# A change to a kernel

A Trainium2 kernel in raw Bass. Each change is traced through the code before it is run; then its result is given, and at the end why.

## The inputs

From the reference program:

~~~python
D_MODEL = 1024
BATCH = 1
SEQ = 512
DEPTH = 2
GRID_W = 64
CTX_LEN = 256
N_EVEN = (DEPTH + 1) // 2
N_ODD = DEPTH // 2
EPS = 1e-6
ML_HEADS = 4
ML_DK = 64
ML_DV = 128
ML_CHUNK = 64
SC_WIDTH = D_MODEL // 2
CONV_K = 3
HYB_SIZES = (ML_HEADS * ML_DK, ML_HEADS * ML_DK, ML_HEADS * ML_DV, ML_HEADS * ML_DV, 4 * ML_HEADS, SC_WIDTH, SC_WIDTH, SC_WIDTH)
HYB_IN = sum(HYB_SIZES)
HYB_OUT = ML_HEADS * ML_DV + SC_WIDTH
ATT_HEADS = 16
KV_HEADS = 4
HEAD_DIM = 64
ATT_IN = (ATT_HEADS + 2 * KV_HEADS) * HEAD_DIM
Q_BLOCK = 128
ROPE_THETA = 10000.0
MLP_HIDDEN = 4 * D_MODEL
DEPTH_2 = 1
CHUNK = 64
N_MEM = 256
SB_HEADS = 8
SB_HEAD_DIM = 64
SB_WIDTH = SB_HEADS * SB_HEAD_DIM
SB_BLOCK = 128
CONV_CH = 256
CONV_WIDTH = 31
SSM_CH = 256
SSM_GROUP = 16
SSM_GROUPS = SSM_CH // SSM_GROUP
SSM_STATE = 64
MIX_WIDTH = SB_WIDTH + CONV_CH + SSM_CH
IN_PROJ = 3 * SB_WIDTH + 2 * CONV_CH + SSM_CH
XA_HEADS = 4
XA_HEAD_DIM = D_MODEL // XA_HEADS
XA_WIDTH = XA_HEADS * XA_HEAD_DIM
def setup_inputs(seed=0):
    out = dict(first_inputs(seed))
    for name, value in second_inputs(seed + 1).items():
        if name != "x":
            out[name + "_2"] = value
    return out
def setup_inputs(seed=0):
    import zlib
    import numpy as np
    out = dict(_drawn_inputs(seed))
    spreads = {}
    factors = {'mlstm_norm_g': 6.261,
     'q_norm_g': 8.0,
     'k_norm_g': 8.0,
     'norm_mix_g_2': 6.666,
     'sb_q_norm_g_2': 8.0,
     'sb_k_norm_g_2': 8.0,
     'conv_dw_b_2': 7.826,
     'conv_ln_g_2': 8.0,
     'conv_ln_b_2': 8.0,
     'ssm_lam_re_2': 8.0,
     'ssm_lam_im_2': 3.111,
     'ssm_log_dt_2': 4.075,
     'ssm_b_re_2': 4.426,
     'ssm_b_im_2': 4.128,
     'ssm_c_re_2': 4.698,
     'ssm_c_im_2': 4.089,
     'branch_norm_g_2': 7.237,
     'norm_xa_g_2': 8.0,
     'norm_mem_g_2': 8.0,
     'xa_q_norm_g_2': 8.0,
     'xa_k_norm_g_2': 8.0,
     'norm_ffn_g_2': 8.0}
    for name, (base, spread) in spreads.items():
        noise = np.random.default_rng([zlib.crc32(name.encode()), seed]).standard_normal(out[name].shape)
        drawn = base * np.exp(spread * noise) if base else spread * noise
        out[name] = __import__('jax').numpy.asarray(drawn.astype(out[name].dtype))
    for name, factor in factors.items():
        out[name] = (out[name] * factor).astype(out[name].dtype)
    return out
~~~

## The kernel

This version passes the check below. Parts that the changes do not touch are left out, as marked.

~~~python
from contextlib import ExitStack
import numpy as np
import concourse.bass as bass
from concourse import mybir
F32 = mybir.dt.float32
F32R = mybir.dt.float32r
ALU = mybir.AluOpType
ACT = mybir.ActivationFunctionType
AX = mybir.AxisListType
P = 128
D = 1024
KC = D // P
NCTX = 256
NX = 512
NT = NCTX + NX
EPS = 1e-6
# ... lines 17 to 21 left out
ATT_HEADS, KV_HEADS, HEAD_DIM = 16, 4, 64
# ... lines 23 to 25 left out
RING = 4
# ... lines 27 to 30 left out
ADA_CHUNKS = 48
ADA_FIRST = 16
ADA_PE = 8
C_ONE, C_ID, C_ROT, C_BLK, C_MF, C_MB, C_TRI, C_NEG, C_MS = range(9)
N_CONST = 9
def column_numbers(spec):
    at, numbers = 0, {}
    for name, n in spec:
        numbers[name] = at
        at += n
    numbers["total"] = at
    return numbers
PC = column_numbers([("ada_b", 96), ("n1g", 16), ("n2g", 16), ("conv_w", 12), ("mn_g", 4), ("gate_b", 4),
# ... lines 44 to 49 stand in the diff
    p += [("q0", "A")] * 2 + [("k0", "A")] * 2 + [("v0", "W")] * 4 + [("o0", "A")] * 4
    p += [("gc0", "A"), ("u0", "V"), ("gb0", "A")] * 4 + [("gate0", "V")]
# ... lines 52 to 61 left out
PLAN = _plan()
def first(kind, nth=0):
    at = [i for i, (k, _) in enumerate(PLAN) if k == kind]
    return at[nth]
T_OUT1 = first("out1")
# ... lines 67 to 69 left out
def block_program(nc, wstream, adastream, xin, mem, cvec, pcols, consts, ropes, ssm_b, ssm_c, small, out):
    stack = ExitStack()
    with stack:
        sems = {}
        def S(name):
            if name not in sems:
                sems[name] = stack.enter_context(nc.semaphore(name))
            return sems[name]
        base = nc.sbuf_base + (-nc.sbuf_base) % 64
        at = [base]
        def sb(name, shape, dt=F32, offset=None):
            size = 4 * int(np.prod(shape[1:]))
            if offset is None:
                offset = at[0]
                at[0] += size + (-size) % 32
            assert offset + size <= nc.sbuf_usable_end, (name, offset, size)
            return nc.alloc_sbuf_tensor_at(name, shape, dt, offset=offset)
        X = sb("X", [P, KC, NT])
        ha_at = at[0]
        HA = sb("HA", [P, 4, 2, NT], F32R)
        hb_at = at[0]
        HB = sb("HB", [P, 4, 2, NT], F32R)
        RAW = sb("RAW", [P, RAW_RING, TILE])
# ... lines 93 to 98 stand in the diff
        MOD = sb("MOD", [P, 2, ADA_CHUNKS, 2])
        MODQ = sb("MODQ", [P, 24])
        CV = sb("CV", [P, KC, 2])
        CVE = sb("CVE", [P, KC, 2])
        AT = sb("AT", [P, KC, 2])
        AS = sb("AS", [P, 6, 2, ML_HEADS])
        prm_at = at[0]
        at[0] += 24 * KC * 4
        ZERO = sb("ZERO", [P, 2])
        EPSC = sb("EPSC", [P, 2])
        LNC = sb("LNC", [P, 2])
        arena = at[0]
# ... lines 111 to 121 left out
        PS = nc.alloc_psum_tensor("PS", [P, 8, 512], F32)
        def const(i, rows=P, cols=P):
            return CST[0:rows, i, 0:cols]
        def pc(col, n=1, rows=P):
            return PCT[0:rows, col:col + n]
        def H(k):
            return (HA if k < 4 else HB)[:, k % 4]
# ... lines 129 to 139 left out
        for _, who in PLAN:
# ... lines 141 to 151 left out
        MB = sb("MB", [P, 2, 2, 512], offset=hb_at)
        EM = sb("EM", [P, 2, 2, 512], offset=hb_at + 8192)
        DT = sb("DT", [P, 4, 512], offset=hb_at + 16384)
# ... lines 155 to 157 left out
        NUM = sb("NUM", [P, 2, 512], offset=arena + 67840)
        CS = sb("CS", [P, 2, NX], offset=ada_at)
# ... lines 160 to 181 stand in the diff
        HSPLIT += [(QH[:, c, :], QL[:, c, :]) for c in range(8)]
        ROPED = [sum(x[4] for x in HJOBS[:j]) for j in range(len(HJOBS) + 1)]
        SLOTS = 11
        SMALL = sb("SMALL", [P, 1536], offset=ada_at)
        PRM = sb("PRM", [P, 24, KC], offset=prm_at)
        KM = sb("KM", [P, KC, NCTX], offset=arena)
# ... lines 188 to 198 left out
        CH = sb("CH", [P, 2, NX + 32], offset=arena + 49152)
# ... lines 200 to 227 left out
        def prm(i, c=None):
            return PRM[:, i, :] if c is None else PRM[:, i, c:c + 1]
# ... lines 230 to 260 left out
        UNITS = [unit_steps(u) for u in range(2 * ML_HEADS)]
# ... lines 262 to 264 left out
        for u in range(len(UNITS)):
            more = u + 1 < len(UNITS)
# ... lines 267 to 275 left out
        def _(sp):
            def load(dst, src, name):
                sp.dma_start(dst, src).then_inc(S(name), 16)
            def ada(i, q=0, stride=0):
                if not isinstance(q, int) or i >= ADA_FIRST + ADA_RING:
                    sp.wait_ge(S("ada_done"), 2 * stride * q + 2 * (i - ADA_PE - ADA_RING + 1))
                load(ADA[:, i % ADA_RING, :], adastream[q * stride + i], f"ada_in{i % ADA_RING}")
            def weights(t, q=0):
                if t >= RAW_RING or not isinstance(q, int):
                    sp.wait_ge(S("w_lo"), q * 16 + t - RAW_RING + 1)
# ... lines 286 to 309 left out
            sp.wait_ge(S("ada_done"), 2 * (2 * ADA_CHUNKS - ADA_PE))
            load(CS[:, :, :], ropes, "ropes_in")
            def stretch(t, end):
                if (end - t) // 16 > 0:
                    with sp.Fori(0, (end - t) // 16) as q:
                        for j in range(16):
                            weights(t + j, q)
# ... lines 317 to 327 stand in the diff
            load(X[:, :, 0:NCTX], ssm_b, "b_in")
            stretch(T_U2 + 8, T_OUT2 + RING)
            sp.wait_ge(S("tile_done"), T_OUT2)
            load(CC[:, :, :, :], ssm_c, "c2_in")
            stretch(T_OUT2 + RING, LAST_TILE)
            for m in range(KC):
                sp.wait_ge(S("x_new"), of_norm("2c", "x_new", m + 1))
                sp.dma_start(out[:, m, :], X[:, m, NCTX:NT]).then_inc(S("out_done"), 16)
            sp.wait_ge(S("out_done"), 16 * KC)
        @block.gpsimd
        def _(pool):
            def low(t, q=0):
                pool.wait_ge(S("w_hi"), q * 4 + t + 1)
                pool.tensor_tensor(HL[:, t % RING, 1, :], RAW[:, t % RAW_RING, :],
                                   HL[:, t % RING, 0, :].bitcast(F32), ALU.subtract).then_inc(S("w_lo"), 1)
# ... lines 343 to 348 left out
                for j in range(t, end):
                    low(j)
# ... lines 351 to 358 stand in the diff
                linked[0] += 1
                ins.then_inc(S("pool_link"), 1)
# ... lines 361 to 367 stand in the diff
            pool.tensor_copy(prm(R_W7C), prm(R_COS))
            link(pool.tensor_copy(prm(R_W7S), prm(R_SIN)))
            wide = 1
            while wide < P:
                wc = prm(R_W7C).unsqueeze(2).to_broadcast([P, KC, wide])
                ws = prm(R_W7S).unsqueeze(2).to_broadcast([P, KC, wide])
# ... lines 374 to 391 left out
            for c in range(KC):
# ... lines 393 to 405 left out
                tt(im, im, PTM[:, :], ALU.subtract).then_inc(S("turned"), 1)
# ... lines 407 to 409 left out
        def _(pe):
# ... lines 411 to 445 left out
            def gemm_pair(t, regions, src, q=0, nk=KC, ready=None):
                pe.wait_ge(S("w_lo"), q * per["T"] + t + 2)
                banks_free(t, q)
                banks_free(t + 1, q)
                for k in range(nk):
                    ready(k)
                    a = src(k)
                    for tt in (t, t + 1):
                        for wp, ap in ((0, 0), (0, 1), (1, 0)):
                            for r in regions:
                                lo, hi = REG[r]
                                mm = pe.matmul(bank(tt % 2, r), HL[:, tt % RING, wp, k * P:(k + 1) * P], a[:, ap, lo:hi],
                                               start=(k == 0 and (wp, ap) == (0, 0)),
                                               stop=(k == nk - 1 and (wp, ap) == (1, 0)))
                        if k == nk - 1:
                            mm.then_inc(S("tile_done"), 1)
# ... lines 462 to 485 left out
            def norm_ready(n):
                def ready(k):
# ... lines 488 to 491 left out
            def mlp(layer, t0, regions):
                nid = f"{layer}b"
                def quarter(q):
# ... lines 495 to 497 left out
                    for j in range(8):
                        def ready(k):
# ... lines 500 to 505 left out
            def mlstm():
# ... lines 507 to 541 left out
                for u, steps in enumerate(UNITS):
# ... lines 543 to 546 left out
                    for i, (b, d, lo, hi, _) in enumerate(steps):
# ... lines 548 to 557 left out
                        pe.matmul(den, const(C_ONE), w, start=opens, stop=ends).then_inc(S("summed"), 1)
                        if u % 2 and d == 1 and b + 2 < 6:
                            scores(u, b + 2)
                        for at_, what in ((0, 0), (1, 1), (4, "sum"), (8, 2), (9, 3)):
                            if in_unit(u, at_) != i:
# ... lines 563 to 565 left out
                                    square_sum(u - 1)
                            elif u + 1 < len(UNITS):
# ... lines 568 to 574 stand in the diff
                                   CV[:, k, v:v + 1].to_broadcast([P, P]), const(C_ID), start=True, stop=True)
            mm.then_inc(S("c_rows"), 1)
# ... lines 577 to 579 left out
            ready = norm_ready("0a")
# ... lines 581 to 592 left out
            ready = None
            gemm_pair(t, "cx", H, ready=lambda k: pe.wait_ge(S("mix0_lo"), 2 * (k + 1) if k < 4 else 5 + k))
# ... lines 595 to 611 left out
            def head_rotate(j):
# ... lines 613 to 617 left out
                pe.matmul(PS[:, 6, :], const(C_ROT), HJOBS[j][2], start=True, stop=True).then_inc(S("hn_rot"), 1)
            for i in range(1, SLOTS + 2):
                if i < SLOTS:
                    gemm(t, "cx" if i < 3 else "x", H)
                    t += 1
                for j, job in enumerate(HJOBS):
                    if job[0] == i - 1:
                        head_sum(j)
                for j, job in enumerate(HJOBS):
# ... lines 627 to 690 stand in the diff
            mlp(1, t, "x")
            t += 64
            def head_sums(hd, j):
                name = hd.name
                slot, parts, n, m, _ = hd.jobs[j]
# ... lines 696 to 704 left out
            ready = norm_ready("2a")
# ... lines 706 to 772 left out
            def stick(h):
# ... lines 774 to 778 left out
                for i in (3, 2, 1, 0):
# ... lines 780 to 783 left out
                    pe.matmul(PS[:, i, lo:lo + P], const(C_ID), const(C_MS), start=False, stop=True,
                              skip_group_check=True).then_inc(S("sb_logits"), 1)
# ... lines 786 to 789 left out
                for i in (3, 2, 1, 0):
                    pe.wait_ge(S("sb_softplus"), 4 * h + 4 - i)
                    for j in range(i, 4):
                        mm = pe.matmul(PS[:, i, j * P:NX], const(C_TRI if j == i else C_NEG),
                                       SPB[:, SB_OFF[j]:SB_OFF[j] + NX - j * P], start=False, stop=True,
                                       skip_group_check=True)
# ... lines 796 to 798 left out
                for i in (3, 2, 1, 0):
                    pe.wait_ge(S("sb_weights"), 4 * h + 4 - i)
                    mm = pe.matmul(PS[p, 6, i * P:NX], VS[:, i, h * 64:h * 64 + 64],
                                   AB[:, h % 2, SB_OFF[i]:SB_OFF[i] + NX - i * P], start=(i == 3), stop=(i == 0),
                                   skip_group_check=True)
# ... lines 804 to 834 left out
            ready = norm_ready("2b")
# ... lines 836 to 882 left out
            def group(t, q, n, before):
# ... lines 884 to 886 left out
                for j in range(8):
                    def ready(k):
# ... lines 889 to 896 left out
        def _(act):
            def high(t, q=0):
# ... lines 899 to 922 left out
            def norm(n, regions, bias):
                act.activation(LNC[:, 0:1], EPSC[:, 0:1], ACT.Ln).then_inc(S("ln_table"), 1)
# ... lines 925 to 931 left out
                act.activation(RS[:, lo:hi], RS[:, lo:hi], ACT.Exp, scale=-0.5).then_inc(S("norm_rsqrt"), 1)
# ... lines 933 to 969 left out
            act.activation(prm(R_DT), pc(PC["ldt"], KC), ACT.Exp).then_inc(S("prm_act"), 1)
            act.wait_ge(S("prm_dve"), 1)
            act.activation(prm(R_MAG), prm(R_T0), ACT.Exp).then_inc(S("prm_act"), 1)
# ... lines 973 to 979 stand in the diff
                square("0a", k, 0, NT, f"x_in{k // 2}", 32)
            act.wait_ge(S("c_rows"), 1)
            act.activation(CB[:, :, :], PS[:, 0:4, :].rearrange("p (v b) n -> p v (b n)", v=2),
                           ACT.Copy).then_inc(S("c_rows_read"), 1)
            for t in range(AHEAD):
                high(t)
# ... lines 986 to 1008 left out
            act.activation(SCR[:, :, :], SCR[:, :, :], ACT.Exp, scale=-1.0).then_inc(S("gate_exp"), 1)
            act.wait_ge(S("gate_exp"), 1)
            act.activation(SCR[:, :, :], SCR[:, :, :], ACT.Ln, bias=1.0).then_inc(S("gate_exp"), 1)
            def broadcast(u, i):
# ... lines 1013 to 1016 left out
                dst = (MB if i < 2 else EM)[:, u % 2, i % 2, 0:n]
# ... lines 1018 to 1031 left out
            def rsqrt_h(u):
# ... lines 1033 to 1036 left out
                act.activation(E2[:, 0:n], E2[:, 0:n], ACT.Exp, scale=-0.5).then_inc(S("h_rsqrt"), 1)
            def high_h(u):
                lo, hi = REG["cx"[u % 2]]
                act.wait_ge(S("h_out"), u + 1)
# ... lines 1041 to 1047 stand in the diff
                for i, (b, d, lo, hi, diag) in enumerate(steps):
                    n = STEP0[u] + i
# ... lines 1050 to 1083 left out
            for i in range(4):
                act.activation(HB[:, i, 0, :], CO[:, i, :], ACT.Copy).then_inc(S("conv_hi"), 1)
# ... lines 1086 to 1097 left out
            def head_rsqrt(j):
# ... lines 1099 to 1104 left out
                act.activation(HR[:, j % 2, 0:hi - lo], HR[:, j % 2, 0:hi - lo], ACT.Exp,
                               scale=-0.5).then_inc(S("hn_rsqrt"), 1)
            for i in range(1, SLOTS + 3):
                if i < SLOTS:
                    tile(t)
                    for j, (slot, r, dst, g, _) in enumerate(HJOBS):
                        if slot != i:
                            continue
                        src = bank(t % 2, r)
# ... lines 1114 to 1121 left out
                for j, job in enumerate(HJOBS):
                    if job[0] == i - 1:
                        head_rsqrt(j)
                for j, job in enumerate(HJOBS):
# ... lines 1126 to 1150 stand in the diff
                t += 1
            norm("1b", "x", shift((1, 3)))
            act.wait_ge(S("norm_hi"), of_norm("1b", "hi", KC))
            for k in range(KC):
                square("2m", k, 0, NCTX, "mem_in", 16)
# ... lines 1156 to 1158 left out
            def head_evac(hd, t, s, reg="x"):
                j = max(i for i in range(len(hd.jobs)) if hd.first_square[i] <= s)
                _, parts, n, _, _ = hd.jobs[j]
                dst, g = parts[s - hd.first_square[j]]
# ... lines 1163 to 1170 left out
            def heads_rsqrt(hd, j):
                _, _, n, _, dim = hd.jobs[j]
# ... lines 1173 to 1177 left out
                act.activation(hd.hr[:, j % 2, 0:n], hd.hr[:, j % 2, 0:n], ACT.Exp,
                               scale=-0.5).then_inc(S(hd.name + "_rsqrt"), 1)
            norm("2a", "cx", lambda k, c: None)
            for i in range(2):
                tile(t)
                act.activation(UU[:, i, :], bank(t % 2, "x"), ACT.Copy).then_inc(S("free_A"), 1)
                t += 1
            for i in range(2):
                tile(t)
# ... lines 1187 to 1193 stand in the diff
                    head_evac(HEADS2, t, s, "x" if i < 8 else "c")
                    s += 1
                    t += 1
                elif i < SLOTS2:
                    for _ in range(4):
                        tile(t)
                        t += 1
                for j, job in enumerate(HEADS2.jobs):
# ... lines 1202 to 1208 left out
                if i == 16:
# ... lines 1210 to 1212 left out
                    act.activation(HT2[:, 1, :], HT2[:, 1, :], ACT.Exp, scale=-0.5).then_inc(S("cv_rsqrt"), 1)
# ... lines 1214 to 1222 left out
            for g in range(4):
                act.wait_ge(S("bt_done"), g + 1)
                act.activation(BT[:, g // 2, 4 * (g % 2):4 * (g % 2) + 4, :],
                               PS[:, 4 + g % 2, :].rearrange("p (c n) -> p c n", n=P), ACT.Copy).then_inc(S("bt_ready"), 1)
# ... lines 1227 to 1234 left out
            for h in range(SB_HEADS):
# ... lines 1236 to 1246 left out
                act.activation(ab, ab, ACT.Exp, scale=-1.0).then_inc(S("sb_ln"), 1)
                act.wait_ge(S("sb_ln"), 2 * h + 1)
                act.activation(ab, ab, ACT.Ln, bias=1.0).then_inc(S("sb_ln"), 1)
                for i in (3, 2, 1, 0):
                    act.wait_ge(S("sb_args"), 4 * h + 4 - i)
                    act.activation(ab[:, SB_OFF[i]:SB_OFF[i] + NX - i * P], PS[:, i, i * P:NX],
                                   ACT.Exp).then_inc(S("sb_weights"), 1)
# ... lines 1254 to 1279 left out
            for k in range(8):
# ... lines 1281 to 1285 left out
                act.activation(H(m)[:, 0, NCTX:NT], TA[:, k % 2, :], ACT.Copy,
                               scale=pc(PC["brg"] + m)).then_inc(S("mix_hi"), 1)
# ... lines 1288 to 1349 left out
        def _(dve):
# ... lines 1351 to 1414 left out
            def mlp(layer, t0, regions, next_norm):
                lo, hi = span(regions)
                free0 = freed_by["V"][t0]
                def quarter(q):
                    def low(j):
                        dve.wait_ge(S(f"hid_v{layer}"), q * 8 + j + 1)
                        dve.wait_ge(S(f"hid_hi{layer}"), q * 8 + j + 1)
                        dve.tensor_tensor(HID[:, j, 1, lo:hi], T2[:, j % 2, lo:hi],
                                          HID[:, j, 0, lo:hi].bitcast(F32), ALU.subtract).then_inc(S(f"hid_ready{layer}"), 1)
# ... lines 1424 to 1430 left out
                    for m in range(8):
# ... lines 1432 to 1438 left out
                        if layer == 0 and m == 7:
                            dve.wait_ge(S("ada_done"), q * 24 + 2 * (60 - ADA_PE))
                            columns = MOD[:, 1, :, :].rearrange("p n c -> p (n c)")
                            dst = columns[:, 24 * q:24 * q + 24] if isinstance(q, int) else columns[:, bass.ds(q * 24, 24)]
                            dve.tensor_copy(dst, MODQ[:, :]).then_inc(S("mod_copied"), 1)
# ... lines 1444 to 1453 left out
            def ada(i, q=0, stride=0):
# ... lines 1455 to 1461 left out
                for v in range(2):
                    col = 2 * i + v
                    dst = columns[:, col:col + 1] if i < ADA_CHUNKS else MODQ[:, col - 2 * ADA_CHUNKS:col - 2 * ADA_CHUNKS + 1]
# ... lines 1465 to 1467 left out
                    dve.tensor_tensor_reduce(ADJ[:, :], tile, CB[:, v, :], 1.0, 0.0, ALU.mult, ALU.add,
                                             dst).then_inc(S("ada_done"), 1)
            def modulation(layer, lo, hi):
                n = hi - lo
                b = pc(PC["ada_b"] + layer * ADA_CHUNKS + lo, n).unsqueeze(2).to_broadcast([P, n, 2])
                src = MOD[:, layer, lo:hi, :]
                if (layer, lo) == (0, 0):
                    dve.wait_ge(S("ada_pe_done"), ADA_PE)
                    src = PS[:, 4, 0:2 * n].rearrange("p (n c) -> p n c", c=2)
                else:
                    dve.wait_ge(S("ada_done"), 2 * (layer * ADA_CHUNKS + hi - ADA_PE))
                link(dve.tensor_tensor(MOD[:, layer, lo:hi, :], src, b, ALU.add))
            def gains(layer, mod, col):
                g = pc(col, KC).unsqueeze(2).to_broadcast([P, KC, 2])
# ... lines 1482 to 1488 stand in the diff
            def ts(out, a, x, y, op0, op1):
                return dve.tensor_scalar(out, a, x, y, op0, op1)
            def tt(out, a, b, op):
                return dve.tensor_tensor(out, a, b, op)
            tt(prm(R_T0), lr, prm(R_DT), ALU.mult).then_inc(S("prm_dve"), 1)
            ts(PCT[:, PC["qs8"]:PC["qs8"] + 1], pc(PC["sbqg"]), 0.125, None, ALU.mult, ALU.bypass)
            link(tt(prm(R_TH), li, prm(R_DT), ALU.mult))
# ... lines 1496 to 1499 left out
            src = prm(R_TH)
            for x in part:
                link(dve.scalar_tensor_tensor(prm(R_T1), prm(R_T3), -float(x), src, ALU.mult, ALU.add))
                src = prm(R_T1)
# ... lines 1504 to 1510 left out
            tt(prm(R_T0), lr, lr, ALU.mult)
            link(tt(prm(R_T3), li, li, ALU.mult))
            link(tt(prm(R_T0), prm(R_T0), prm(R_T3), ALU.add))
            dve.reciprocal(prm(R_T0), prm(R_T0))
            tt(prm(R_FR), prm(R_AR), lr, ALU.mult)
            tt(prm(R_FI), prm(R_AI), lr, ALU.mult)
            tt(prm(R_T2), prm(R_AI), li, ALU.mult)
            link(tt(prm(R_T3), prm(R_AR), li, ALU.mult))
# ... lines 1519 to 1530 stand in the diff
            dve.wait_ge(S("c_rows_read"), 1)
            for i in range(ADA_PE, ADA_FIRST):
# ... lines 1533 to 1587 left out
            def scan(dst, src, op, d):
# ... lines 1589 to 1593 left out
                for sl, n in parts:
                    other = ZERO[0:4, 0:1].to_broadcast([4, n]) if op == ALU.add else src[:, sl]
                    link(dve.tensor_tensor_scan(dst[:, sl], src[:, sl], other, start, op, op))
                    start = dst[:, 0:1]
            for d in range(2):
                scan(SCR[:, d], G[:, 2 * d + 1], ALU.add, d)
            dve.tensor_tensor(G[:, 0:4:2, :], G[:, 0:4:2, :], SCR[:, :, :], ALU.subtract).then_inc(S("gate_rows"), 1)
            dve.wait_ge(S("gate_rows"), 1)
            for d in range(2):
                scan(G[:, 2 * d + 1], G[:, 2 * d], ALU.max, d)
# ... lines 1604 to 1611 stand in the diff
                dve.wait_ge(S("summed"), STEP0[u + 1])
                if u:
# ... lines 1614 to 1648 left out
            def low_h(u):
                lo, hi = REG["cx"[u % 2]]
                dve.wait_ge(S("h_hi"), u + 1)
                dve.tensor_tensor(HA[:, u // 2, 1, lo:hi], E1[:, 0:hi - lo], HA[:, u // 2, 0, lo:hi].bitcast(F32),
                                  ALU.subtract).then_inc(S("mix0_lo"), 1)
            def mask(n):
# ... lines 1655 to 1663 left out
                dve.tensor_tensor(MD[:, i % 2, :], MB[:, u % 2, d, diag - j0:diag - j0 + P],
                                  const(C_MF if d == 0 else C_MB), ALU.add).then_inc(S("diag"), 1)
# ... lines 1666 to 1693 left out
            for i in range(4):
                dve.wait_ge(S("conv_hi"), i + 1)
                dve.tensor_tensor(HB[:, i, 1, :], CO[:, i, :], HB[:, i, 0, :].bitcast(F32),
                                  ALU.subtract).then_inc(S("mix0_lo"), 1)
# ... lines 1698 to 1715 left out
            def head_scale(j):
                _, r, dst, _, _ = HJOBS[j]
# ... lines 1718 to 1720 left out
                refined(dst, dst, HR[:, j % 2, 0:n], HEAD_DIM).then_inc(S("hn_scaled"), 1)
            def head_rope(j):
                _, r, dst, _, rope = HJOBS[j]
# ... lines 1724 to 1729 left out
                dve.tensor_tensor(dst, dst, HT[:, 1, :], ALU.add).then_inc(S("hn_roped"), 1)
                dve.wait_ge(S("hn_roped"), ROPED[j] + 1)
            def head_low(j):
                dve.wait_ge(S("hn_high"), j + 1)
                hi, lo = HSPLIT[j]
                dve.tensor_tensor(lo, HJOBS[j][2], hi.bitcast(F32), ALU.subtract).then_inc(S("hn_low"), 1)
# ... lines 1736 to 1743 left out
                    head_low(i - 4)
            va, vl = (v[:, :, :].rearrange("p b (k d) -> p b k d", d=64) for v in (VA, VL))
# ... lines 1746 to 1788 stand in the diff
            for k in range(KC):
                acc_square("2m", k, 0, NCTX)
# ... lines 1791 to 1795 left out
            def heads_scale(hd, j):
                _, parts, n, _, dim = hd.jobs[j]
# ... lines 1798 to 1832 left out
            def taps(n):
                for k in range(tap[0], min(tap[0] + n, CONV_W)):
                    for c in range(2):
                        w = pc(PC["dww"] + c * CONV_W + k)
                        src = CH[:, c, k:k + NX]
# ... lines 1838 to 2077 left out
    at = 0
# ... lines 2079 to 2099 left out
    for at, name in ((PC["qg"], "q_norm_g"), (PC["kg"], "k_norm_g"), (PC["sbqg"], "sb_q_norm_g_2"), (PC["sbkg"], "sb_k_norm_g_2")):
        put(at, np.concatenate([x[name][0]] * 2)[:, None])
    for at, name in ((PC["mixg"], "norm_mix_g_2"), (PC["dwb"], "conv_dw_b_2"), (PC["lng"], "conv_ln_g_2"),
                     (PC["lnb"], "conv_ln_b_2"), (PC["brg"], "branch_norm_g_2"), (PC["xag"], "norm_xa_g_2"),
                     (PC["memg"], "norm_mem_g_2"), (PC["xqg"], "xa_q_norm_g_2"), (PC["xkg"], "xa_k_norm_g_2"),
                     (PC["ffng"], "norm_ffn_g_2"), (PC["lamr"], "ssm_lam_re_2"), (PC["lami"], "ssm_lam_im_2"),
                     (PC["ssd"], "ssm_d_2")):
# ... lines 2107 to 2177 left out
~~~

## The check

Each version is built for the chip and then run in the instruction-level simulator with its race detector on. The run must end, and the outputs must be finite and agree with the reference within bounds. A version can fail by a data race, a semaphore race, a deadlock, NaN or inf, wrong values, a read of memory that it has not written, or a refusal by the build. The simulator fills memory that was never written with NaN and refuses most reads of bytes that still belong to an earlier tile. The race detector takes semaphore waits and drains, with what follows from them, as order. Queue order serves between TensorE's matmuls and transposes, except in the row-tile case below; on another engine it does not order a compute instruction's write after an earlier compute instruction's read, whatever the distance. It also counts as data races, when nothing orders them, two engines on one PSUM bank and 32-partition quadrant, reads included; two matmuls from different row tiles of one tiling mode into one bank and quadrant; and two Pool instructions in which different Q7 cores both read or both write the same 16 partitions, the cores being counted from each operand's start partition. A wait on an engine's compute instruction covers its earlier compute instructions. Most reads of SBUF or PSUM bytes last written under another tensor's name are refused, padding included.

## Change 1, to the kernel above

~~~diff
--- before.py
+++ after.py
@@ -44,6 +44,7 @@
            ("qg", 1), ("kg", 1), ("mixg", 8), ("sbqg", 1), ("sbkg", 1), ("dww", 62), ("dwb", 2),
            ("lng", 2), ("lnb", 2), ("brg", 8), ("xag", 8), ("memg", 8), ("xqg", 2), ("xkg", 2),
            ("ffng", 8), ("qs8", 1), ("lamr", 8), ("lami", 8), ("ldt", 8), ("ssd", 2)])
+ONCE = {n: i + 1 for i, n in enumerate(("eps_set", "prm_ready", "c_silu", "a_cols", "v_split", "att_fixed"))}
 PLAN = []
 def _plan():
     p = []
@@ -93,6 +94,7 @@
         HL = sb("HL", [P, RING, 2, TILE], F32R)
         ada_at = at[0]
         ADA = sb("ADA", [P, ADA_RING, TILE])
+        cb_at = at[0]
         CB = sb("CB", [P, 2, D])
         CST = sb("CST", [P, N_CONST, P])
         PCT = sb("PCT", [P, PC["total"]])
@@ -160,22 +162,37 @@
         QH = sb("QH", [P, KC, NX], F32R, offset=arena)
         QL = sb("QL", [P, KC, NX], F32R, offset=arena + 16384)
         QA = sb("QA", [P, KC, NX], offset=arena + 16384)
-        KH = sb("KH", [P, 2, NT], F32R, offset=arena + 32768)
-        KL = sb("KL", [P, 2, NT], F32R, offset=arena + 38912)
-        KA = sb("KA", [P, 2, NT], offset=arena + 38912)
+        KHL = sb("KHL", [P, KV_HEADS, NT], F32R, offset=arena + 32768)
+        KH = sb("KH", [P, 2, NT], F32R, offset=arena + 63488)
+        KL = sb("KL", [P, 2, NT], F32R, offset=cb_at)
+        KA = sb("KA", [P, 2, NT], offset=cb_at)
         VH = sb("VH", [P, 6, KV_HEADS, P], F32R, offset=arena + 45056)
         VL = sb("VL", [P, 6, 256], F32R, offset=arena + 57344)
         VA = sb("VA", [P, 6, 256], offset=arena + 57344)
         HSQ = sb("HSQ", [P, 2, NX], offset=arena + 45056)
         HR = sb("HR", [P, 2, NX], offset=arena + 49152)
         HT = sb("HT", [P, 2, NX], offset=arena + 53248)
-        PH = sb("PH", [P, 2, NX], F32R, offset=ada_at)
-        PL = sb("PL", [P, 2, NX], F32R, offset=ada_at + 4096)
-        PA = sb("PA", [P, 2, NX], offset=ada_at + 4096)
-        RC = sb("RC", [P, NX], offset=arena + 63488)
-        RD = sb("RD", [64, NX], offset=arena + 65536)
-        MR = sb("MR", [P, NX], F32R, offset=arena + 65536)
-        SM = sb("SM", [P, ATT_HEADS * 4], offset=arena + 67584)
+        PH01 = sb("PH01", [P, 2, 2, 256], F32R, offset=ada_at)
+        PL01 = sb("PL01", [P, 2, 2, 256], F32R, offset=ada_at + 4096)
+        PA01 = sb("PA01", [P, 2, 2, 256], offset=ada_at + 4096)
+        PH2 = sb("PH2", [P, 2, NT], F32R, offset=hb_at + 12288)
+        PL2 = sb("PL2", [P, 2, NT], F32R, offset=hb_at + 18432)
+        PA2 = sb("PA2", [P, 2, NT], offset=hb_at + 18432)
+        PROBS = [(PH01[:, i], PL01[:, i], PA01[:, i]) for i in range(2)]
+        PROBS += [(PH2[:, :, 0:256], PL2[:, :, 0:256], PA2[:, :, 0:256])]
+        QB = sb("QB", [P, 3, NX], F32R, offset=arena + 63488)
+        QC = sb("QC", [P, 3, NX], F32R, offset=cb_at)
+        RC = sb("RC", [P, NX], offset=cb_at + 6144)
+        RD = sb("RD", [64, NX], offset=arena + 69632)
+        SM = sb("SM", [P, ATT_HEADS * 4], F32R, offset=arena + 71680)
+        IDR = sb("IDR", [P, P], F32R, offset=arena + 71936)
+        def key_row(kv, kb):
+            s = 3 * kv + kb // 2
+            return H(s // 2)[:, s % 2, kb % 2 * P:(kb % 2 + 1) * P]
+        def kv_of(n):
+            return 2 * (n // 8) + n % 2
+        def halves(x):
+            return x.rearrange("p (a b) -> p a b", a=2)
         HJOBS = [(1 + c, r, KA[:, c, REG[r][0]:REG[r][1]], PC["kg"], r == "x") for c in range(2) for r in "xc"]
         HJOBS += [(3 + c, "x", QA[:, c, :], PC["qg"], True) for c in range(8)]
         HSPLIT = [(KH[:, c, REG[r][0]:REG[r][1]], KL[:, c, REG[r][0]:REG[r][1]]) for c in range(2) for r in "xc"]
@@ -317,11 +334,30 @@
                     t += (end - t) // 16 * 16
                 for j in range(t, end):
                     weights(j)
-            stretch(t, 116)
+            stretch(t, T_OUT1 + RING + 1)
             sp.wait_ge(S("norm_scaled"), of_norm("1a", "scaled", KC))
             load(X[:, :, 0:NCTX], mem, "mem_in")
-            stretch(116, T_OUT1 + 8)
-            sp.wait_ge(S("att_low"), ATT_HEADS)
+            def move(dst, src, name):
+                sp.dma_start(dst.bitcast(F32), src.bitcast(F32)).then_inc(S(name), 16)
+            sp.wait_ge(S("hn_low"), 4)
+            for kv in range(KV_HEADS):
+                p, c = slice(64 * (kv % 2), 64 * (kv % 2) + 64), kv // 2
+                move(KHL[0:64, kv, :], KH[p, c, :], "k_in")
+                move(KHL[64:P, kv, :], KL[p, c, :], "k_in")
+                for i in range(3):
+                    s = 3 * kv + i
+                    move(H(s // 2)[0:64, s % 2, 0:256], KH[p, c, 256 * i:256 * i + 256], "k_in")
+            sp.wait_ge(S("k_in"), 16 * 5 * KV_HEADS)
+            for n in range(ATT_HEADS):
+                p, c = slice(64 * (n % 2), 64 * (n % 2) + 64), n // 2
+                sp.wait_ge(S("hn_low"), 4 + c + 1)
+                if n >= 3:
+                    sp.wait_ge(S("att_scores"), 6 * (n - 2))
+                move(QB[0:64, n % 3, :], QH[p, c, :], f"q_in{n % 3}")
+                move(QB[64:P, n % 3, :], QH[p, c, :], f"q_in{n % 3}")
+                move(QC[0:64, n % 3, :], QL[p, c, :], f"q_in{n % 3}")
+            stretch(T_OUT1 + RING + 1, T_OUT1 + 8)
+            sp.wait_ge(S("att_low"), ATT_HEADS // 2)
             load(SMALL[:, :], small, "small_in")
             stretch(T_OUT1 + 8, T_U2 + 8)
             sp.wait_ge(S("norm_scaled"), of_norm("2a", "scaled", KC))
@@ -351,8 +387,8 @@
             lows(0, T_OUT1 + AHEAD)
             for g in range(6 * ATT_HEADS):
                 pool.wait_ge(S("att_ph"), g + 1)
-                pool.tensor_tensor(PL[:, g % 2, :], PA[:, g % 2, :], PH[:, g % 2, :].bitcast(F32),
-                                   ALU.subtract).then_inc(S("att_prob"), 1)
+                high, rest, full = PROBS[g % 3]
+                pool.tensor_tensor(rest, full, high.bitcast(F32), ALU.subtract).then_inc(S("att_prob"), 1)
             lows(T_OUT1 + AHEAD, T_OUT2 + AHEAD)
             linked = [0]
             def link(ins):
@@ -361,7 +397,7 @@
                 pool.wait_ge(S("pool_link"), linked[0])
             def tt(out, a, b, op):
                 return pool.tensor_tensor(out, a, b, op)
-            pool.wait_ge(S("prm_ready"), 1)
+            pool.wait_ge(S("dve_once"), ONCE["prm_ready"])
             pool.wait_ge(S("tile_done"), T_OUT2)
             pool.memset(TC[:, :, 0:1], 1.0)
             pool.memset(TS_[:, :, 0:1], 0.0)
@@ -568,7 +604,7 @@
                                 broadcast(u + 1, what)
                 square_sum(len(UNITS) - 1)
             pe.wait_ge(S("params_in"), 32)
-            pe.wait_ge(S("c_silu"), 1)
+            pe.wait_ge(S("dve_once"), ONCE["c_silu"])
             for v in range(2):
                 for k in range(KC):
                     mm = pe.matmul(PS[:, 2 * v + k // 4, k % 4 * P:(k % 4 + 1) * P],
@@ -627,64 +663,70 @@
                     if job[0] == i - 2:
                         head_rotate(j)
             pe.wait_ge(S("hn_low"), len(HJOBS))
-            pe.wait_ge(S("v_split"), 1)
+            pe.wait_ge(S("dve_once"), ONCE["v_split"])
+            pe.wait_ge(S("k_in"), 16 * 5 * KV_HEADS)
+            pe.wait_ge(S("dve_once"), ONCE["att_fixed"])
+            def rows_read(v):
+                if v >= 0 and v % 5 == 4:
+                    pe.wait_ge(S("att_shift"), v // 5 + 1)
+                elif v >= 0:
+                    pe.wait_ge(S("att_max"), 4 * (v // 5) + v % 5 + 1)
             def att_rows(n, b):
-                u, c, p = 4 * n + b, n // 2, slice(64 * (n % 2), 64 * (n % 2) + 64)
-                if u >= 2:
-                    pe.wait_ge(S("att_max"), u - 1)
+                v = 5 * n + b
+                if b == 0:
+                    pe.wait_ge(S(f"q_in{n % 3}"), 48 * (n // 3 + 1))
+                rows_read(v - 2)
                 for bk, lo, hi in ((0, 0, 512), (1, 512, NT)):
-                    mm = pe.matmul(PS[:, 2 * (u % 2) + bk, 0:hi - lo], QH[p, c, b * P:(b + 1) * P],
-                                   KH[p, c // 4, lo:hi], start=True, stop=True)
+                    mm = pe.matmul(PS[:, 2 * (v % 2) + bk, 0:hi - lo], QB[:, n % 3, b * P:(b + 1) * P],
+                                   KHL[:, kv_of(n), lo:hi], start=True, stop=True)
                 mm.then_inc(S("att_rows"), 1)
             def att_turn(n):
                 pe.wait_ge(S("att_max"), 4 * n + 4)
-                if n >= 2:
-                    pe.wait_ge(S("att_out"), n - 1)
                 for b in range(4):
-                    mm = pe.matmul(PS[0:1, 6 + n % 2, b * P:(b + 1) * P], SM[:, 4 * n + b:4 * n + b + 1],
-                                   const(C_ID), start=True, stop=True)
+                    mm = pe.matmul(PS[0:1, 2 * (n % 2), b * P:(b + 1) * P], SM[:, 4 * n + b:4 * n + b + 1],
+                                   IDR[:, :], start=True, stop=True)
                 mm.then_inc(S("att_turn"), 1)
             def att_scores(n, kb):
-                g, c, p = 6 * n + kb, n // 2, slice(64 * (n % 2), 64 * (n % 2) + 64)
+                g, kv = 6 * n + kb, kv_of(n)
                 if g >= 2:
                     pe.wait_ge(S("att_exp"), g - 1)
-                keys = slice(kb * P, (kb + 1) * P)
                 dst = PS[:, 4 + g % 2, :]
-                pe.matmul(dst, KH[p, c // 4, keys], QH[p, c, :], start=True, stop=False)
-                pe.matmul(dst, KH[p, c // 4, keys], QL[p, c, :], start=False, stop=False)
-                pe.matmul(dst, KL[p, c // 4, keys], QH[p, c, :], start=False, stop=False)
+                pe.matmul(dst, KHL[:, kv, kb * P:(kb + 1) * P], QB[:, n % 3, :], start=True, stop=False)
                 if kb == 0:
                     pe.wait_ge(S("att_shift"), n + 1)
-                ones = VH[64:65, 0, 0, 64:65].to_broadcast([1, P])
-                pe.matmul(dst, ones, MR[64:65, :], start=False, stop=True).then_inc(S("att_scores"), 1)
-            def att_values(n, kb):
-                g, j = 6 * n + kb, n % 2
-                kv = 2 * (n // 8) + j
+                pe.matmul(dst, key_row(kv, kb), QC[:, n % 3, :], start=False, stop=True).then_inc(S("att_scores"), 1)
+            def att_values(g):
+                n, kb = g // 6, g % 6
+                kv = kv_of(n)
+                high, rest, _ = PROBS[g % 3]
+                if kb == 0 and n >= 2:
+                    pe.wait_ge(S("att_out"), n - 1)
+                dst = halves(PS[:, 6 + n % 2, :])
+                pe.wait_ge(S("att_ph"), g + 1)
+                pe.matmul(dst, VH[:, kb, kv, :], high, start=(kb == 0), stop=False)
+                pe.matmul(halves(PS[0:64, 6 + n % 2, :]), VL[:, kb, 64 * kv:64 * kv + 64], high,
+                          start=False, stop=(kb == 5), skip_group_check=True)
                 pe.wait_ge(S("att_prob"), g + 1)
-                dst = PS[:, 6 + n % 2, :]
-                pe.matmul(dst, VH[:, kb, kv, :], PH[:, g % 2, :], start=(kb == 0), stop=False)
-                pe.matmul(PS[0:64, 6 + n % 2, :], VL[:, kb, 64 * kv:64 * kv + 64], PH[:, g % 2, :],
-                          start=False, stop=(kb == 5), skip_group_check=True)
-                pe.matmul(dst, VH[:, kb, kv, :], PL[:, g % 2, :], start=False,
-                          stop=(kb == 5)).then_inc(S("att_values"), 1)
+                pe.matmul(dst, VH[:, kb, kv, :], rest, start=False, stop=(kb == 5)).then_inc(S("att_values"), 1)
             for b in range(4):
                 att_rows(0, b)
             att_turn(0)
-            for n in range(ATT_HEADS):
-                for kb in range(6):
-                    att_scores(n, kb)
-                    if kb >= 2:
-                        att_values(n, kb - 2)
-                    elif n:
-                        att_values(n - 1, kb + 4)
-                    if n + 1 < ATT_HEADS:
-                        if kb < 4:
-                            att_rows(n + 1, kb)
-                        elif kb == 4:
-                            att_turn(n + 1)
-            att_values(ATT_HEADS - 1, 4)
-            att_values(ATT_HEADS - 1, 5)
-            gemm_pair(t, "x", H, ready=lambda k: pe.wait_ge(S("att_low"), 2 * k + 2))
+            for b in range(2):
+                att_rows(1, b)
+            for g in range(6 * ATT_HEADS):
+                n, kb = g // 6, g % 6
+                att_scores(n, kb)
+                if g >= 3:
+                    att_values(g - 3)
+                if kb < 2 and n + 1 < ATT_HEADS:
+                    att_rows(n + 1, kb + 2)
+                if kb == 2 and n + 1 < ATT_HEADS:
+                    att_turn(n + 1)
+                if kb >= 4 and n + 2 < ATT_HEADS:
+                    att_rows(n + 2, kb - 4)
+            for g in range(6 * ATT_HEADS - 3, 6 * ATT_HEADS):
+                att_values(g)
+            gemm_pair(t, "x", H, ready=lambda k: pe.wait_ge(S("att_low"), k + 1))
             for j in range(2, 8):
                 gemm(t + j, "x", H)
             t += 8
@@ -973,7 +1015,7 @@
             act.wait_ge(S("prm_dve"), 2)
             act.activation(prm(R_SIN), prm(R_T1), ACT.Sin)
             act.activation(prm(R_T2), prm(R_T1), ACT.Sin, scale=0.5).then_inc(S("prm_act"), 1)
-            act.wait_ge(S("eps_set"), 1)
+            act.wait_ge(S("dve_once"), ONCE["eps_set"])
             act.wait_ge(S("c_in"), 16)
             act.activation(CVE[:, :, :], CV[:, :, :], ACT.Exp, scale=-1.0).then_inc(S("c_exp"), 1)
             for k in range(KC):
@@ -1041,7 +1083,7 @@
                 act.activation(HA[:, u // 2, 0, lo:hi], E1[:, 0:hi - lo], ACT.Copy).then_inc(S("h_hi"), 1)
             for i in range(4):
                 broadcast(0, i)
-            act.wait_ge(S("a_cols"), 1)
+            act.wait_ge(S("dve_once"), ONCE["a_cols"])
             for u, steps in enumerate(UNITS):
                 j0, j1 = REG["cx"[u % 2]]
                 act.wait_ge(S("bank7_read"), USE7["bc", u, 3] + 1)
@@ -1126,25 +1168,23 @@
                     if job[0] == i - 3:
                         act.wait_ge(S("hn_ready"), j + 1)
                         act.activation(HSPLIT[j][0], job[2], ACT.Copy).then_inc(S("hn_high"), 1)
-            def att_exp(n, kb):
-                g = 6 * n + kb
+            def att_exp(g):
+                high, _, full = PROBS[g % 3]
                 act.wait_ge(S("att_scores"), g + 1)
-                if g >= 2:
-                    act.wait_ge(S("att_values"), g - 1)
-                act.activation(PA[:, g % 2, :], PS[:, 4 + g % 2, :], ACT.Exp,
-                               scale=HEAD_DIM ** -0.5).then_inc(S("att_exp"), 1)
+                if g >= 3:
+                    act.wait_ge(S("att_values"), g - 2)
+                act.activation(full, halves(PS[:, 4 + g % 2, :]), ACT.Exp, scale=HEAD_DIM ** -0.5).then_inc(S("att_exp"), 1)
                 act.wait_ge(S("att_exp"), g + 1)
-                act.activation(PH[:, g % 2, :], PA[:, g % 2, :], ACT.Copy).then_inc(S("att_ph"), 1)
-            def att_high(n):
-                c, p = n // 2, slice(64 * (n % 2), 64 * (n % 2) + 64)
-                act.wait_ge(S("att_out"), n + 1)
-                act.activation(H(c)[p, 0, NCTX:NT], RC[p, :], ACT.Copy).then_inc(S("att_high"), 1)
-            for n in range(ATT_HEADS):
-                for kb in range(6):
-                    att_exp(n, kb)
-                    if kb == 4 and n:
-                        att_high(n - 1)
-            att_high(ATT_HEADS - 1)
+                act.activation(high, full, ACT.Copy).then_inc(S("att_ph"), 1)
+            def att_high(c):
+                act.wait_ge(S("att_out"), 2 * c + 2)
+                act.activation(H(c)[:, 0, NCTX:NT], RC[:, :], ACT.Copy).then_inc(S("att_high"), 1)
+            for g in range(6 * ATT_HEADS):
+                att_exp(g)
+                n = g // 6
+                if g % 6 == 0 and n >= 3 and n % 2:
+                    att_high((n - 3) // 2)
+            att_high(ATT_HEADS // 2 - 1)
             for i in range(8):
                 tile(t)
                 square("1b", i, NCTX, NT, "x_new", of_norm("1a", "x_new", i + 1))
@@ -1187,7 +1227,7 @@
                 act.activation(HT2[:, i, :], bank(t % 2, "x"), ACT.Exp, scale=-1.0).then_inc(S("free_A"), 1)
                 tile(t + 1)
                 t += 2
-            act.wait_ge(S("prm_ready"), 1)
+            act.wait_ge(S("dve_once"), ONCE["prm_ready"])
             s = 0
             for i in range(SLOTS2 + 1):
                 if i < 8 or 9 <= i < 17:
@@ -1482,7 +1522,7 @@
                 link(dve.scalar_tensor_tensor(AT[:, :, :], MOD[:, layer, mod * KC:(mod + 1) * KC, :], 1.0, g,
                                               ALU.add, ALU.mult))
             dve.memset(ZERO[:, :], 0.0)
-            dve.memset(EPSC[:, :], EPS).then_inc(S("eps_set"), 1)
+            dve.memset(EPSC[:, :], EPS).then_inc(S("dve_once"), 1)
             dve.wait_ge(S("params_in"), 32)
             dve.wait_ge(S("prm_act"), 1)
             lr, li = pc(PC["lamr"], KC), pc(PC["lami"], KC)
@@ -1519,12 +1559,12 @@
             tt(prm(R_FR), prm(R_FR), prm(R_T2), ALU.add)
             link(tt(prm(R_FI), prm(R_FI), prm(R_T3), ALU.subtract))
             tt(prm(R_FR), prm(R_FR), prm(R_T0), ALU.mult)
-            tt(prm(R_FI), prm(R_FI), prm(R_T0), ALU.mult).then_inc(S("prm_ready"), 1)
-            dve.wait_ge(S("prm_ready"), 1)
+            tt(prm(R_FI), prm(R_FI), prm(R_T0), ALU.mult).then_inc(S("dve_once"), 1)
+            dve.wait_ge(S("dve_once"), ONCE["prm_ready"])
             dve.wait_ge(S("c_exp"), 1)
             link(dve.tensor_scalar(CVE[:, :, :], CVE[:, :, :], 1.0, None, ALU.add))
             link(dve.reciprocal(CVE[:, :, :], CVE[:, :, :]))
-            dve.tensor_tensor(CV[:, :, :], CV[:, :, :], CVE[:, :, :], ALU.mult).then_inc(S("c_silu"), 1)
+            dve.tensor_tensor(CV[:, :, :], CV[:, :, :], CVE[:, :, :], ALU.mult).then_inc(S("dve_once"), 1)
             for k in range(KC):
                 acc_square("0a", k, 0, NT)
             dve.wait_ge(S("params_in"), 32)
@@ -1604,8 +1644,8 @@
             dve.tensor_tensor(SCR[:, :, :], SCR[:, :, :], G[:, 1:4:2, :], ALU.add).then_inc(S("gate_rows"), 1)
             dve.wait_ge(S("bank7_written"), 1)
             dve.tensor_copy(AS[:, :, :, :].rearrange("p b d h -> p d b h"),
-                            PS[:, 7, 0:48].rearrange("p (d b h) -> p d b h", d=2, b=6)).then_inc(S("a_cols"), 1)
-            dve.wait_ge(S("a_cols"), 1)
+                            PS[:, 7, 0:48].rearrange("p (d b h) -> p d b h", d=2, b=6)).then_inc(S("dve_once"), 1)
+            dve.wait_ge(S("dve_once"), ONCE["a_cols"])
             dve.sem_inc(S("bank7_read"), 1)
             def denominators(u):
                 n = REG["cx"[u % 2]][1] - REG["cx"[u % 2]][0]
@@ -1746,43 +1786,58 @@
             dve.tensor_copy(VH[:, :, :, 64:P],
                             const(C_ONE)[:, 0:64].unsqueeze(1).unsqueeze(1).to_broadcast([P, 6, KV_HEADS, 64]))
             link(dve.tensor_copy(VH[:, :, :, 0:64], va))
-            dve.tensor_tensor(vl, va, VH[:, :, :, 0:64].bitcast(F32), ALU.subtract).then_inc(S("v_split"), 1)
+            dve.tensor_tensor(vl, va, VH[:, :, :, 0:64].bitcast(F32), ALU.subtract).then_inc(S("dve_once"), 1)
+            dve.tensor_copy(IDR[:, :], const(C_ID))
+            marks = const(C_ID)[64:P, 64:65].unsqueeze(1).to_broadcast([64, 2, 256])
+            for k in range(6):
+                dve.tensor_copy(H(k)[64:P, :, 0:256], marks)
+            dve.wait_ge(S("k_in"), 16 * 5 * KV_HEADS)
+            dve.tensor_copy(QC[64:P, :, :], const(C_ID)[64:P, 0:1].unsqueeze(1).to_broadcast([64, 3, NX])).then_inc(
+                S("dve_once"), 1)
+            dve.wait_ge(S("dve_once"), ONCE["att_fixed"])
             def att_max(n, b):
                 u = 4 * n + b
                 dve.wait_ge(S("att_rows"), u + 1)
-                src = PS[:, 2 * (u % 2):2 * (u % 2) + 2, :].rearrange("p b n -> p (b n)")[:, 0:NT]
+                at_ = 2 * ((5 * n + b) % 2)
+                src = PS[:, at_:at_ + 2, :].rearrange("p b n -> p (b n)")[:, 0:NT]
                 dve.reduce_max(SM[:, u:u + 1], src, AX.X).then_inc(S("att_max"), 1)
             def att_shift(n):
                 dve.wait_ge(S("att_turn"), n + 1)
-                if n:
-                    dve.wait_ge(S("att_scores"), 6 * n)
-                dve.tensor_scalar(MR[64:65, :], PS[0:1, 6 + n % 2, :], -1.0, None, ALU.mult).then_inc(S("att_shift"), 1)
+                if n >= 3:
+                    dve.wait_ge(S("att_scores"), 6 * (n - 2))
+                dve.tensor_scalar(QC[64:65, n % 3, :], PS[0:1, 2 * (n % 2), :], -1.0, None,
+                                  ALU.mult).then_inc(S("att_shift"), 1)
             def att_out(n):
                 p = slice(64 * (n % 2), 64 * (n % 2) + 64)
                 dve.wait_ge(S("att_values"), 6 * n + 6)
+                if n:
+                    dve.wait_ge(S("att_out"), n)
                 link(dve.reciprocal(RD[:, :], PS[64:P, 6 + n % 2, :]))
                 dve.tensor_tensor(RC[p, :], PS[0:64, 6 + n % 2, :], RD[:, :], ALU.mult).then_inc(S("att_out"), 1)
-            def att_low(n):
-                c, p = n // 2, slice(64 * (n % 2), 64 * (n % 2) + 64)
-                dve.wait_ge(S("att_high"), n + 1)
-                dve.tensor_tensor(H(c)[p, 1, NCTX:NT], RC[p, :], H(c)[p, 0, NCTX:NT].bitcast(F32),
+            def att_low(c):
+                dve.wait_ge(S("att_high"), c + 1)
+                dve.tensor_tensor(H(c)[:, 1, NCTX:NT], RC[:, :], H(c)[:, 0, NCTX:NT].bitcast(F32),
                                   ALU.subtract).then_inc(S("att_low"), 1)
+                dve.wait_ge(S("att_low"), c + 1)
             for b in range(4):
                 att_max(0, b)
             att_shift(0)
+            for b in range(2):
+                att_max(1, b)
             for n in range(ATT_HEADS):
-                more = n + 1 < ATT_HEADS
-                for kb in range(6):
-                    if kb < 4 and more:
-                        att_max(n + 1, kb)
-                    if kb == 1 and n:
-                        att_out(n - 1)
-                    if kb == 4 and n:
-                        att_low(n - 1)
-                if more:
+                if n + 1 < ATT_HEADS:
+                    att_max(n + 1, 2)
+                    att_max(n + 1, 3)
                     att_shift(n + 1)
+                if n >= 3 and n % 2:
+                    att_low((n - 3) // 2)
+                if n:
+                    att_out(n - 1)
+                if n + 2 < ATT_HEADS:
+                    att_max(n + 2, 0)
+                    att_max(n + 2, 1)
             att_out(ATT_HEADS - 1)
-            att_low(ATT_HEADS - 1)
+            att_low(ATT_HEADS // 2 - 1)
             residual_tiles(t + 10, "x", (1, 2), "1a", "1b")
             gains(1, 4, PC["n2g"] + KC)
             norm("1b", "x")
~~~

### Trace

1. The diff in order.
 - `ONCE` numbers six one-time DVE events on one semaphore, `dve_once`.
 - `cb_at` names CB's offset. KA/KL move to it, KH to arena+63488, and KHL is new at arena+32768.
 - QB overlays KH, and QC overlays KL. RC, RD and SM move, IDR is new, and PH/PL/PA become three slots (`PROBS`), the third in HB.
 - SP gains K moves (`k_in`) and Q moves (`q_in0..2`), and its weight stretch now ends at T_OUT1+RING+1.
 - Pool uses `PROBS[g % 3]`.
 - PE scores take two matmuls, values lag by three, and rows and turns share banks 0 to 3.
 - ACT and DVE follow, with `att_high` and `att_low` per pair of heads.

2. `dve_once`. The increments in DVE order are EPSC memset (1), R_FI (2), CV (3), AS copy (4), `vl` (5), QC fill (6). `ONCE` gives the same order. One engine makes all of them, so each wait names one event. Waits 1 to 6 agree with their sites.

3. Bytes.
 - KHL is 4·768·4 = 12288, 32768 to 45056, where VH starts. VH ends at 57344 and VL at 63488.
 - KH and QB are 6144 each, ending at 69632. RD ends at 71680, SM at 71936, IDR at 72448.
 - NUM already reached 71936, so the visible growth is 512 bytes; the total cannot be formed.
 - KL and QC take cb_at to +6144 and RC takes +6144 to +8192, exactly CB.

4. Is CB still read when ACT writes KA there? SP's wait `ada_done` 2·(96−ADA_PE) stands before the ropes load. DVE's last `ada` precedes its norm "1a", PE's slot tiles wait on that norm, and ACT writes KA after those tiles. The chain covers it.

5. Context columns of H. `move(H(s // 2)[0:64, s % 2, 0:256], ...)` runs s = 0..11, so H(0) to H(5). PH2 begins at hb_at+12288, which is H(6), and PA2/PL2 at +18432, H(7); both use columns 0:256. Do gemms still read those columns? PE uses "cx" only for i < 3. `hn_low` 4 belongs to job 3, slot 2, so tile 2 has finished. The V tile lines are left out; `SLOTS` starting at 1 puts another slot ahead of these. DVE's marks write rows 64:128 after `v_split`, disjoint from the DMA rows. Output columns 256:768 do not meet either.

6. K and Q moves. Each kv has 2 + 3 = 5 moves, 20 in all, and every waiter uses 320, the full sum. The Trainium skill's DMA page says only the full count shows data landed. QB over KH: SP waits `k_in` before the first Q move. QC over KL: DVE waits `k_in` before writing QC[64:P]. Head n adds 48 to `q_in{n%3}`. For n=3 SP waits `att_scores` 6, all of head 0; for n=15 it waits 78, heads 0 to 12. PE's earlier wait on the same semaphore precedes those scores, so no increment of a later head can meet it. Both move sides are bitcast to F32, so HWDGE makes no cast, and the values were already rounded as F32R.

7. Arithmetic. QB is [QH; QH] and KHL is [KH; KL], giving KH·QH + KL·QH. `marks` is identity column 64 on rows 64:128: row 64 is 1, the rest 0. QC is Q low in 0:64, −max in row 64, zeros below from identity column 0. The second matmul gives KH·QL − max. `key_row(kv,kb)` with kv=3, kb=5 gives s=11, H(5)[1], columns 128:256, which matches the move i=2. SM in F32R rounds the max, but the same shift serves numerator and denominator. All rows of QB, QC, KHL and key_row have writers under their names.

8. PSUM banks 0 to 3. Row v=5n+b uses pair v%2, and the turn is v=5n+4, whose pair is n%2, as written. v=6 is rows(1,1); `rows_read(4)` waits `att_shift` 1. v=7 waits max of v=5, `att_max` 5. The turn waits `att_max` 4n+4. At n=15 the turn is v=79, bank 2, and DVE reads bank 2. No pair is rewritten before its read. Before v=0 and v=1, PE waited all `hn_low` and `v_split`.

9. Probability slots. exp(g) waits `att_values` g−2, meaning value g−3 finished, and that value waited on `att_ph` and `att_prob`. So ACT's own old read and Pool's access are covered. Does PE stall? Step g issues scores(g), which needs exp(g−2), then value g−3. exp(g) needs exactly value g−3, so no cycle. Value 18 at g=21 waits `att_out` 2 and bank 7 is the one att_out(1) read.

10. DVE and ACT crossing. Loop 2 ends with att_out(1) and max(4,0), max(4,1). ACT's att_high(0) follows exp(18) and waits `att_out` 2. DVE loop 3 does max(4,2), max(4,3), shift(4), then low(0), then att_out(2). shift(4) needs turn(4) at g=20, whose scores need exp(18), already before the high. rows(4,0) at g=16 needs Q of head 4, released at 12 scores. For n=15, low(6) waits high(6), issued after exp(90), which waits `att_out` 14 from loop 14. high(7) and low(7) close the tail. No cycle.

11. RC and RD. att_out(2) overwrites RC rows 0:64. DVE has waited `att_high` 1 and its own `att_low` 1. RD is guarded by the self-wait `att_out` n. shift(n) overwrites QC row 64 after `att_scores` 6(n−2), head n−3 complete; the first three follow the `att_fixed` wait.

12. SP weights. Its last weight before the moves waits `w_lo` ≥ T_OUT1+RING+1−RAW_RING. Pool reaches T_OUT1+AHEAD before attention. This holds if RAW_RING+AHEAD ≥ 5; the constants are left out. SMALL over PH01 waits `att_low` 8, which follows all values.

13. Operands. `halves` gives [P,2,256] on both sides, within one bank. The turn is F32R against F32R with an output of one partition. `reduce_max` into F32R accumulates no sum. The Trainium skill does not say anything against a one-column float32r stationary.

14. No printed line yields a fault. The riskiest new access is QC's reuse of KL bytes, closed by the two `k_in` waits of 320. The remaining doubts are the hidden ring constants and builder rules for DMA-fed F32R operands. The forecast is a pass.

Verdict before the run: it passes the check (chance of passing: 77 in 100).

### Result

The version passed the check. It also gave the right result on a Trainium2 chip.

## Why change 1 passed

A near version failed with a data race:

~~~text
RaceCondition: Single-core race (core 0)
WRITE(RD_113) without proper synchronization with prior op READ(RD_113) which is DVE instruction #1154, but this WRITE is only synchronized with DVE instructions through #1153.
Prior Instruction I-15835 : DVE TensorTensor wait:S[dve_link]>=173 out=[dt.float32@RC_112_set:[[512, 64], [1, 512]]] in=[dt.float32@PS_set+3072:[[4096, 64], [1, 512]], dt.float32@RD_113_set:[[512, 64], [1, 512]]] op=AluOpType.mult  update:S[att_out]++1
Current Instruction I-15837 : DVE Reciprocal wait:S[att_values]>=96 out=[dt.float32@RD_113_set:[[512, 64], [1, 512]]] in=[dt.float32@PS_set+265728:[[4096, 64], [1, 512]]]  update:S[dve_link]++1
~~~

From that version to this one:

~~~diff
--- before.py
+++ after.py
@@ -1811,4 +1811,6 @@
                 p = slice(64 * (n % 2), 64 * (n % 2) + 64)
                 dve.wait_ge(S("att_values"), 6 * n + 6)
+                if n:
+                    dve.wait_ge(S("att_out"), n)
                 link(dve.reciprocal(RD[:, :], PS[64:P, 6 + n % 2, :]))
                 dve.tensor_tensor(RC[p, :], PS[0:64, 6 + n % 2, :], RD[:, :], ALU.mult).then_inc(S("att_out"), 1)
~~~

The fragile place is `RD`, a single buffer that every `att_out` rewrites. The rule, from the check's text, is that DVE queue order does not order a write after an earlier read.

In the near version the reciprocal waiting `att_values` 96 (6·15+6, head 15) overwrites `RD`. DVE was synchronized only through #1153, and #1154 is head 14's TensorTensor, which reads `RD` and increments `att_out`. By the code #1153 is likely head 14's reciprocal, covered by its `link`. The added `dve.wait_ge(S("att_out"), n)` waits for 15 and so covers that read.

Earlier heads had indirect cover. For most, `att_shift` waits a turn that waits `att_max` values issued after the previous `att_out`. For head 14, `att_low(6)` waits `att_high` 7, which waited `att_out` 14. Between heads 14 and 15 neither stands: there is no further max or shift, and `att_low(7)` comes after `att_out(15)`. PE's values of head 15 waited only for `att_out` 14.

The kernel before the change ran `att_low(n - 1)` between consecutive `att_out` calls, through `att_high` n. Pairing the heads removed that cover for the last one. The version with the wait passed the simulator and gave the right result on the chip. The near version on a chip: not run.

The trace in hindsight. The forecast was right. Step 11 decided it: "RD is guarded by the self-wait `att_out` n" is the line that the near version lacks. The step did not show which head needs it; the count gives head 15 alone. Step 4 rested on left-out lines for where the last `ada` stands, step 5 on left-out lines and a guess about the V tiles, and step 12 on `RAW_RING` and `AHEAD`. Step 13 left the builder's view of the F32R operands open. The pass settles for this version that the build accepts them and that the checker finds no race in those places; the chip result shows correct output there.

To carry over. When per-item work on DVE is regrouped into pairs and a scratch buffer is still rewritten per item, list for each rewrite the wait that covers the previous read, the last item above all, since its neighbours may have carried the only cover.
